# A change to a kernel

A Trainium2 kernel in raw Bass. Each change is traced through the code before it is run; then its result is given, and at the end why.

## The inputs

From the reference program:

~~~python
D_MODEL = 1024
BATCH = 1
SEQ = 512
DEPTH = 1
CTX_LEN = 256
GRID_W = 64
ROPE_BASE = 10000.0
NORM_EPS = 1e-6
DA_HEADS = 4
DA_QK_DIM = 64
DA_V_DIM = 2 * DA_QK_DIM
DA_WIDTH = DA_HEADS * DA_V_DIM
Q_BLOCK = 128
GLA_HEADS = 4
GLA_K_DIM = 64
GLA_V_DIM = 128
GLA_WIDTH = GLA_HEADS * GLA_V_DIM
GLA_GATE_RANK = 16
GLA_GATE_TAU = 16.0
GLA_CHUNK = 64
MIX_WIDTH = DA_WIDTH + GLA_WIDTH
IN_PROJ_SIZES = (DA_HEADS * 2 * DA_QK_DIM, DA_HEADS * 2 * DA_QK_DIM, DA_WIDTH,
                 GLA_HEADS * GLA_K_DIM, GLA_HEADS * GLA_K_DIM, GLA_WIDTH, GLA_WIDTH,
                 GLA_GATE_RANK, GLA_GATE_RANK)
IN_PROJ_DIM = sum(IN_PROJ_SIZES)
N_GROUPS = 4
EXPERTS_PER_GROUP = 8
N_EXPERTS = N_GROUPS * EXPERTS_PER_GROUP
TOP_K = 2
EXPERT_HIDDEN = 512
DISPATCH_BLOCK = 128
DEPTH_2 = 2
N_BRANCHES = 3
NA_HEADS = 8
NA_HEAD_DIM = 64
NA_WIDTH = NA_HEADS * NA_HEAD_DIM
NA_WIN_H = 8
NA_WIN_W = 16
GM_GROUPS = 4
GM_CHUNK = 128
GM_GROUP_DIM = 128
MLA_HEADS = 8
MLA_Q_RANK = 256
def setup_inputs(seed=0):
    out = dict(first_inputs(seed))
    for name, value in second_inputs(seed + 1).items():
        if name != "x":
            out[name + "_2"] = value
    return out
def setup_inputs(seed=0):
    import zlib
    import numpy as np
    out = dict(_drawn_inputs(seed))
    spreads = {}
    factors = {'norm_mix_g': 7.044,
     'norm_ffn_g': 3.747,
     'da_lambda': 8.0,
     'da_subln_g': 8.0,
     'gla_gate_b': 5.829,
     'gla_norm_g': 8.0,
     'router_group_b': 8.0,
     'router_expert_b': 7.042,
     'final_norm_g': 2.71,
     'ctx_2': 3.259,
     'g_norm1_2': 8.0,
     'g_norm2_2': 4.594,
     'na_q_gain_2': 8.0,
     'na_k_gain_2': 8.0,
     'na_rpb_2': 34.104,
     'gm_ln_g_2': 8.0,
     'gm_ln_b_2': 8.0,
     'gm_b_s_2': 8.0,
     'mla_cq_gain_2': 8.0,
     'mla_ckv_gain_2': 8.0,
     'mla_q_gain_2': 8.0,
     'mla_k_gain_2': 8.0}
    for name, (base, spread) in spreads.items():
        noise = np.random.default_rng([zlib.crc32(name.encode()), seed]).standard_normal(out[name].shape)
        drawn = base * np.exp(spread * noise) if base else spread * noise
        out[name] = jnp.asarray(drawn.astype(out[name].dtype))
    for name, factor in factors.items():
        out[name] = (out[name] * factor).astype(out[name].dtype)
    return out
~~~

## The kernel

This version passes the check below. Parts that the changes do not touch are left out, as marked.

~~~python
import math
from contextlib import ExitStack
import numpy as np
import concourse.bass as bass
from concourse import mybir
F32 = mybir.dt.float32
F32R = mybir.dt.float32r
I32 = mybir.dt.int32
U32 = mybir.dt.uint32
ALU = mybir.AluOpType
ACT = mybir.ActivationFunctionType
AX = mybir.AxisListType.X
P = 128
D = 1024
KT = D // P
TL, TC = 4, 2
TA = TL + TC
NTOK = TA * P
# ... lines 19 to 21 left out
BANK = 512
DQ, DK, DV, GQ, GK, GV, GR, LRF, LRB, IN1 = 0, 512, 1024, 1536, 1792, 2048, 2560, 3072, 3088, 3104
NK, NV, CKV, KR, NQ, GU, GMV, CQ, GATES = 0, 512, 1024, 1152, 1184, 1696, 2208, 2720, 2976
PW = IN1
# ... lines 26 to 28 left out
HALF = 4096
C_ID, C_TF, C_TB, C_BLK, C_US, C_CH = 0, 128, 256, 384, 512, 640
C_R1C, C_R1S, C_R2C, C_R2S, C_NM, C_NB = 642, 898, 1154, 1282, 1410, 1474
C_I32, C_E64, C_ONE, C_ROW, C_TA, C_TZ, C_TK, C_N = 1538, 1570, 1602, 1730, 1746, 1874, 2002, 2006
R_C, R_G, R_NAQ, R_NAK, R_BS, R_N, R_MB, R_ALL = 0, 48, 96, 98, 100, 108, 108, 252
def constants():
    c = np.zeros((P, C_N), np.float32)
    i = np.arange(P)
    same = i[:, None] // CHUNK == i[None, :] // CHUNK
# ... lines 38 to 48 left out
    for n, (cc, cs) in ((16, (C_R1C, C_R1S)), (8, (C_R2C, C_R2S))):
# ... lines 50 to 53 left out
        for at, t in ((cc, cos), (cs, sin)):
            c[:, at:at + TL * 4 * n] = t.reshape(TL, P, 4 * n).transpose(1, 0, 2).reshape(P, -1)
    col = i % 64
# ... lines 57 to 63 stand in the diff
    c[:, C_ONE:C_ONE + P] = 1.0
    c[:, C_ROW:C_ROW + 16] = np.arange(16)
    return c
class Plan:
    def __init__(self, n, owners):
        self.mm0, self.own, self.val = n["mm"], owners, []
        for o in owners:
            if o != "-":
                n[o] += 1
            self.val.append(n.get(o, 0))
        n["mm"] += len(owners)
    def done(self, i):
        return self.mm0 + i + 1
def program(nc, I, out):
    ctx = ExitStack()
    with ctx:
        at = {}
# ... lines 81 to 84 left out
        def over(name, base, first, width):
            return nc.alloc_sbuf_tensor_at(name, [P, width], F32R, offset=at[base] + 4 * first)
        def sem(name):
            return ctx.enter_context(nc.semaphore(name))
        ring = sb("ring", [P, 2 * HALF])
        xl = sb("xl", [P, TA, D])
        hT = sb("hT", [P, KT * NTOK])
        pj = sb("pj", [P, TA * PW])
        cst = sb("consts", [P, C_N])
        small = sb("small", [P, 1296])
        Z = sb("Z", [P, 10700])
        ps = ctx.enter_context(nc.psum_tensor("ps", [P, 8 * BANK], F32))
        hT_hi, hT_lo = over("hT_hi", "hT", 0, 6144), over("hT_lo", "pj", 12288, 6144)
        h1_hi, h1_lo = over("h1_hi", "pj", 6144, 6144), over("h1_lo", "xl", 0, 6144)
# ... lines 99 to 105 stand in the diff
            return ps[:, b * BANK:b * BANK + n]
        def C(at, n=P):
            return cst[:, at:at + n]
        ident = C(C_ID)
        cols = small[:, 0:R_ALL]
        modc = small[:, 252:540].rearrange("p (l n) -> p l n", l=3)
        Ac = small[:, 540:636].rearrange("p (l w n k) -> p l w n k", l=3, w=2, n=2)
        st = small[:, 640:1240]
# ... lines 114 to 116 left out
        hTd = nc.dram_tensor("hTd", (P, KT * NTOK), F32, kind="Internal").ap()
# ... lines 118 to 120 left out
        stage_done = sem("stage_done")
        mm_done, evac_a, evac_v = sem("mm_done"), sem("evac_a"), sem("evac_v")
        EV = {"a": evac_a, "v": evac_v}
        slot_in = [sem("slot0_in"), sem("slot1_in")]
        params_in, cols_in, mod_st = sem("params_in"), sem("cols_in"), sem("mod_st")
        modr_in, mod_in = [sem(f"modr{l}_in") for l in range(3)], [sem(f"mod_slot{i}_in") for i in range(6)]
        raw_in, w_hi_ok, w_lo_ok = [sem(f"raw_slot{i}_in") for i in range(4)], sem("w_hi_ok"), sem("w_lo_ok")
        hh_ok, ht_tmp, h1_read, out_read, h1_hi_ok, h1_lo_ok = (sem(x) for x in ("hh_ok", "ht_tmp", "h1_read", "out_read", "h1_hi_ok", "h1_lo_ok"))
        hl_ok, half_used, hh_back = sem("hl_ok"), sem("half_used"), [sem("hh_back_a"), sem("hh_back_v")]
# ... lines 130 to 136 stand in the diff
        x_in = sem("x_in")
        silu_c = sem("silu_c")
        sumsq, var, std, xn_ok = sem("sumsq"), sem("var"), sem("std"), sem("xn_ok")
        s_done, s_free_v = sem("s_done"), sem("s_free_v")
        mx_ok, e_ok, a_ok, t_done = sem("mx_ok"), sem("e_ok"), sem("a_ok"), sem("t_done")
        et_a, et_v, o_done, y_ok = sem("et_a"), sem("et_v"), sem("o_done"), sem("y_ok")
# ... lines 143 to 152 left out
        prm2, rp_ok, rp_in, tb_free, tb_ok = sem("prm2"), sem("rp_ok"), sem("rp_in"), sem("tb_free"), sem("tb_ok")
        tb_in = [sem("tb_in0"), sem("tb_in1")]
        spill, unspill = sem("spill"), sem("unspill")
# ... lines 156 to 160 left out
        def fence(eng, n):
            eng.drain().then_inc(stage_done, 1)
            n["fence"] += 4
            eng.wait_ge(stage_done, n["fence"])
# ... lines 165 to 180 left out
        rows = Z[:, 0:P]
# ... lines 182 to 428 left out
        ALLT, LAT = tuple(range(TA)), tuple(range(TL))
# ... lines 430 to 439 left out
        ET = [Z[:, 6144:6912], Z[:, 6912:7680]]
# ... lines 441 to 476 left out
        def pe_attn(pe, n, heads, units):
            A = Attn(n, heads, units)
# ... lines 479 to 503 left out
                        nc.tensor.matmul(b[:, 0:512], q, kT[u["head"] % 2][rs, 0:512], start=True, stop=True)
                    nc.tensor.matmul(b[:, 512:768], q, kT[u["head"] % 2][rs, 512:768], start=True, stop=True).then_inc(s_done, 1)
# ... lines 506 to 524 left out
            def values(i):
                u = units[i]
                if A.et[i][0] is not None:
                    pe.wait_ge(et_a, A.et[i][0])
                pe.wait_ge(et_v, A.et[i][1])
                if i:
                    pe.wait_ge(y_ok, A.y[i - 1])
                for t in u["keys"]:
                    last = nc.tensor.matmul(bank(6, u["dv"]), ET[i % 2][:, 128 * t:128 * t + 128], u["v"](t),
                                            start=(t == u["keys"][0]), stop=(t == u["keys"][-1]))
                last.then_inc(o_done, 1)
# ... lines 536 to 570 left out
            def exps(i):
                u = units[i]
                k0 = 128 * u["keys"][0]
                for m in range(A.nm):
                    g = A.nm * i + m
                    if i >= A.depth:
                        act.wait_ge(t_done, A.t[i - A.depth][1])
                    act.wait_ge(mx_ok, A.mx[g])
                    E = A.E(i, m)[:, k0:768]
                    src = E if u["bias"] is not None else ps[:, 1024 * (g % 2) + k0:1024 * (g % 2) + 768]
                    act.activation(E, src, ACT.Exp, bias=stat(i, m), scale=1.0 if u["bias"] is not None else u["scale"],
                                   accum_out=stat(i, 2 + m)).then_inc(e_ok, 1)
# ... lines 583 to 598 left out
        def dve_attn(dve, n, heads, units, lam=None, tables=None):
# ... lines 600 to 617 left out
                    nc.vector.tensor_scalar(stat(i, m), stat(i, 6 + m), -1.0 if u["bias"] is not None else -u["scale"],
                                            None, ALU.mult).then_inc(mx_ok, 1)
# ... lines 620 to 661 left out
        def da_spec():
            def src(h):
                return lambda side, t: pjt[:, t, (DK if side == "k" else DQ) + 128 * h:(DK if side == "k" else DQ) + 128 * h + 128]
            heads = [(P, src(h), LAT, None) for h in range(4)]
            units = [dict(head=h, rows=((0, 64), (64, 128)), qt=t, keys=ALLT, bias=None, scale=64 ** -0.5, combine=True,
                          v=lambda kt, h=h: pjt[:, kt, DV + 128 * h:DV + 128 * h + 128], dv=128,
                          y=pjt[:, t, DQ + 128 * h:DQ + 128 * h + 128]) for h in range(4) for t in LAT]
            return heads, units
# ... lines 670 to 683 left out
        def rms_heads(eng, who, n, tiles, view, H, dh, gain, mul=1.0, at=0):
# ... lines 685 to 973 left out
        def plan_turn(n, nk, tiles):
            return Plan(n, "av" * (nk * len(tiles) // 8) if (nk * len(tiles)) % 8 == 0 else "a" * (nk * len(tiles) // 4))
        def pe_turn(pe, n, nk, tiles, src):
            p = plan_turn(n, nk, tiles)
            i = 0
            for t in tiles:
                for k0 in range(0, nk, 4):
                    if i >= 8:
                        pe.wait_ge(EV[p.own[i - 8]], p.val[i - 8])
                    for k in range(4):
                        last = nc.tensor.transpose(bank(i % 8)[:, 128 * k:128 * k + 128], src(k0 + k, t), ident)
                    last.then_inc(mm_done, 1)
                    i += 1
# ... lines 987 to 1316 left out
        TQ = (ALLT, LAT)
        BL2 = [[(NK, NV, ALLT, "a"), (NQ, GU, TQ[l], "a"), (GMV, CQ, TQ[l], "a"), (CQ, GATES, TQ[l], "a"), (CKV, NQ, ALLT, "a"),
                (GU, GMV, TQ[l], "a"), (NV, CKV, ALLT, "a")] for l in range(2)]
        lng, lnb = Z[:, 8588:9100], Z[:, 9100:9612]
        cqg, ckg, qg, kg = Z[:, 9612:9868], Z[:, 9868:9996], Z[:, 9996:10092], Z[:, 10092:10188]
# ... lines 1322 to 1328 stand in the diff
        rpbd = nc.dram_tensor("rpbd", (2, 120, 64 * P), F32, kind="Internal")
        def pool_params2(pool, l):
            for dst, name in ((lng, "gm_ln_g_2"), (lnb, "gm_ln_b_2"), (cqg, "mla_cq_gain_2"), (ckg, "mla_ckv_gain_2"),
                              (qg, "mla_q_gain_2"), (kg, "mla_k_gain_2")):
                pool.dma_start(dst, I[name][l].partition_broadcast(P)).then_inc(prm2, 16)
# ... lines 1334 to 1336 left out
            pool.dma_start(rpt[0:120, 48:79], I["na_rpb_2"][l].rearrange("h r c -> (h r) c")).then_inc(rp_in, 16)
# ... lines 1338 to 1360 stand in the diff
            def __init__(self, n, l):
                self.fp, self.hu = n.get("fp", 0), n.get("hu", 0)
# ... lines 1363 to 1374 left out
        def sp_proj(sp, n, l, rel):
            R = Proj(n, l)
            for x, (j, k0, k1, _) in enumerate(R.pieces):
                c0, c1 = BL2[l][j][:2]
# ... lines 1379 to 1385 left out
        def proj_width(l, R, x):
            j, k0, k1, _ = R.pieces[x]
            return (k1 - k0) * (BL2[l][j][1] - BL2[l][j][0])
        def proj_round(act, n, l, R, x):
# ... lines 1390 to 1394 left out
                act.wait_ge(*R.used[x - 2])
# ... lines 1396 to 1402 stand in the diff
                pool.tensor_tensor(WP[x % 2][1][:, 0:w], raw[x % 2][:, 0:w], WP[x % 2][0][:, 0:w], ALU.subtract).then_inc(w_lo_ok, 1)
        def pe_proj(pe, n, l):
            R = Proj(n, l)
            for x, (j, k0, k1, g0) in enumerate(R.pieces):
                c0, c1, ts, _ = BL2[l][j]
# ... lines 1408 to 1423 left out
        def act_project(act, n, l):
            R = Proj(n, l)
# ... lines 1426 to 1452 left out
        def dve_project(dve, n, l):
# ... lines 1454 to 1494 left out
            dve.wait_ge(evac_a, ends[3])
            rms_heads(dve, "v", n, TQ[l], hv(CQ, 1, 256), 1, 256, cqg)
# ... lines 1497 to 1529 stand in the diff
            p = plan_gm(n, l)
# ... lines 1531 to 1553 left out
        def plan_t(n, pairs):
            return Plan(n, ("av" * len(pairs))[:-(-len(pairs) // 4)])
        def pe_t(pe, n, pairs):
            p = plan_t(n, pairs)
            for i in range(len(p.own)):
                if i >= 8:
                    pe.wait_ge(EV[p.own[i - 8]], p.val[i - 8])
                for j, (src, _) in enumerate(pairs[4 * i:4 * i + 4]):
                    last = nc.tensor.transpose(bank(i % 8)[:, P * j:P * j + P], src, ident)
                last.then_inc(mm_done, 1)
        def each_t(eng, n, who, pairs):
            p = plan_t(n, pairs)
            for i in range(len(p.own)):
                if p.own[i] == who:
                    eng.wait_ge(mm_done, p.done(i))
                    for j, (_, dst) in enumerate(pairs[4 * i:4 * i + 4]):
# ... lines 1570 to 1575 stand in the diff
        def BUQ(l):
            return [(0, 512, TQ[l]), (512, 768, TQ[l])]
        BUKV = [(0, 512, ALLT, "a"), (512, 1024, ALLT, "a")]
# ... lines 1579 to 1593 left out
        def dve_mla_keys(dve, n, l):
            for t in ALLT:
                nc.vector.tensor_copy(kview(t)[:, :, 0:64], pjt[:, t, 0:1024].rearrange("p (h d) -> p h d", h=8)[:, :, 0:64])
                nc.vector.tensor_copy(kview(t)[:, :, 64:96], pjt[:, t, KR:KR + 32].unsqueeze(1).broadcast_to([P, 8, 32]))
            dve.drain()
# ... lines 1599 to 1632 stand in the diff
                        sp.wait_ge(w_lo_ok, p.fp + 2 * j0 + y0 + 1)
                if y < 2:
# ... lines 1635 to 1664 stand in the diff
            nt = len(TQ[l])
            def half(y, k0, b, t):
# ... lines 1667 to 1670 left out
            for j in range(6):
                pe.wait_ge(w_lo_ok, p.fp + 2 * j + 1)
                for t in TQ[l]:
                    if j:
                        pe.wait_ge(evac_a, p.val[2 * (nt * (j - 1) + t)])
                    last = half(0, 0, t, t)
# ... lines 1677 to 1691 stand in the diff
            act.wait_ge(unspill, 32 * (l + 1))
            act.activation(hT_hi[:, 0:3072], hT[:, 0:3072], ACT.Copy).then_inc(hh_back[0], 1)
# ... lines 1694 to 1724 left out
        XM = lambda t: pj[:, D * t:D * t + D]
# ... lines 1726 to 1808 left out
        FH = D * 4 // 512
# ... lines 1810 to 1942 left out
        def WO2(l):
# ... lines 1944 to 1970 stand in the diff
            n["fence"] = f0 + 4 * STAGES2
        def plan_attn(n, heads, units):
            Attn(n, heads, units)
        def pool_layer(pool, n, l):
# ... lines 1975 to 1977 left out
# ... lines 1978 to 1994 stand in the diff
            plan_t(n, acc_pairs(l))
# ... lines 1996 to 2002 left out
        def pe_layer(pe, n, l):
            pe_norm_split(pe, n, TA, 0)
# ... lines 2005 to 2026 stand in the diff
# ... lines 2027 to 2036 left out
        def act_layer(act, n, l):
            act_norm_split(act, n, TA, l + 1, 0)
            fence(act, n)
            act.dma_start(hTd, hT_hi[:, :].bitcast(F32)).then_inc(spill, 16)
# ... lines 2041 to 2051 stand in the diff
            each_lin(act, n, BUKV, "a", act_put)
            rms_heads(act, "a", n, TQ[l], qview, 8, 96, qg)
# ... lines 2054 to 2064 stand in the diff
            load_gate(act, l + 1, 2)
            each_t(act, n, "a", acc_pairs(l))
# ... lines 2067 to 2073 left out
        def dve_layer(dve, n, l):
            dve_norm_split(dve, n, TA, l + 1, 0)
# ... lines 2076 to 2086 stand in the diff
            dve_mla_queries(dve, n, l)
# ... lines 2088 to 2098 stand in the diff
            each_t(dve, n, "v", acc_pairs(l))
# ... lines 2100 to 2107 left out
        block = ctx.enter_context(nc.Block())
# ... lines 2109 to 2112 left out
        def _(sp):
            n, rel = tally(), [0, 0]
# ... lines 2115 to 2132 left out
            plan_route(n)
# ... lines 2134 to 2139 stand in the diff
                sp_layer(sp, n, rel, l)
            F = 4 * NF
            sp.wait_ge(stage_done, F)
# ... lines 2143 to 2145 left out
        def _(pool):
# ... lines 2147 to 2182 left out
            plan_turn(n, KT, LAT)
# ... lines 2184 to 2189 stand in the diff
        def _(pe):
# ... lines 2191 to 2327 left out
~~~

## The check

Each version is built for the chip and then run in the instruction-level simulator with its race detector on. The run must end, and the outputs must be finite and agree with the reference within bounds. A version can fail by a data race, a semaphore race, a deadlock, NaN or inf, wrong values, a read of memory that it has not written, or a refusal by the build. The simulator fills memory that was never written with NaN and refuses most reads of bytes that still belong to an earlier tile.

## Change 1, to the kernel above

~~~diff
--- before.py
+++ after.py
@@ -57,7 +57,7 @@
     c0 = np.clip(col - 8, 0, 48)
     kc = np.arange(64)
     inw = (kc[None] >= c0[:, None]) & (kc[None] < c0[:, None] + 16)
-    c[:, C_NM:C_NM + 64] = inw
+    c[:, C_NM:C_NM + 64] = 8.0 * inw
     c[:, C_NB:C_NB + 64] = np.where(inw, 0.0, NEG)
     c[:, C_I32:C_I32 + 32] = np.arange(32, 0, -1)
     c[:, C_E64:C_E64 + 32] = np.arange(32) * CAP
@@ -99,7 +99,7 @@
         w_hi, w_lo = over("w_hi", "Z", 0, 4096), over("w_lo", "Z", 4096, 4096)
         hm_lo = over("hm_lo", "xl", 0, 6144)
         wp_hi, wp_lo = over("wp_hi", "ring", 4096, 4096), over("wp_lo", "Z", 2048, 4096)
-        wm_hi, wm_lo = over("wm_hi", "pj", 9216, 4096), over("wm_lo", "pj", 13312, 4096)
+        wm_hi, wm_lo = over("wm_hi", "Z", 0, 4096), over("wm_lo", "Z", 4096, 4096)
         hTk = hT[:, :].rearrange("p (k n) -> p k n", k=KT)
         pjt = pj[:, :].rearrange("p (t n) -> p t n", t=TA)
         def bank(b, n=BANK):
@@ -130,7 +130,8 @@
         wr_ok = sem("wr_ok")
         proj_in = [sem("proj_slot0_in"), sem("proj_slot1_in")]
         x_out, x_back = sem("x_out"), sem("x_back")
-        mring_in = [sem(f"merge_slot{i}_in") for i in range(5)]
+        mring_in = [sem(f"merge_slot{i}_in") for i in range(4)]
+        r_ok = sem("r_ok")
         modq_in, modq_T = sem("modq_in"), sem("modq_T")
         mod_done, mod_out, modT_done, modc_ok = sem("mod_done"), sem("mod_out"), sem("modT_done"), sem("modc_ok")
         modb_ok, modd_in, cols_done, cols_ok = sem("modb_ok"), sem("modd_in"), sem("cols_done"), sem("cols_ok")
@@ -1322,7 +1323,7 @@
         wsr = Z[:, 10188:10700].rearrange("p (g q) -> p g q", g=4)
         wsT = Z[:, 8076:8588]
         rpt = Z[:, 7948:8076]
-        tbt = [hT[:, 0:1792], hT[:, 1792:3584]]
+        tbt = [Z[:, 6144:7936], hT[:, 0:1792], hT[:, 1792:3584], Z[:, 6144:7936]]
         Qf = hT[:, 0:4608].rearrange("p (t n) -> p t n", t=TA)
         cqT = Z[:, 0:1536].rearrange("p (k n) -> p k n", k=2)
         ckT = Z[:, 1536:2304].rearrange("p (k n) -> p k n", k=1)
@@ -1338,23 +1339,22 @@
             pool.wait_ge(rp_in, 32 * l + 16)
             pool.dma_start(rpbd.ap()[l].rearrange("r (m n) -> r m n", n=P), rpt[0:120, :].unsqueeze(1).broadcast_to([120, 64, P])).then_inc(rp_in, 16)
             pool.wait_ge(rp_in, 32 * l + 32)
-        def pool_bias(pool, l, pairs):
-            for q in pairs:
-                if q >= 2:
-                    pool.wait_ge(tb_free, 4 * l + q - 1)
-                t4 = tbt[q % 2].rearrange("p (h j c) -> p h j c", h=2, j=14)
-                for h in range(2):
-                    for half in range(2):
-                        off = (l * 120 + (2 * q + h) * 15 + 1 - half) * 64 * P + 63
-                        src = bass.AP(tensor=rpbd, offset=off, ap=[[P - 1, 64], [64 * P, 14], [1, 64]])
-                        pool.dma_start(t4[64 * half:64 * half + 64, h], src).then_inc(tb_in[q % 2], 16)
+        def load_table(pool, l, q):
+            t4 = tbt[q].rearrange("p (h j c) -> p h j c", h=2, j=14)
+            for h in range(2):
+                for half in range(2):
+                    off = (l * 120 + (2 * q + h) * 15 + 1 - half) * 64 * P + 63
+                    src = bass.AP(tensor=rpbd, offset=off, ap=[[P - 1, 64], [64 * P, 14], [1, 64]])
+                    pool.dma_start(t4[64 * half:64 * half + 64, h], src).then_inc(tb_in[q % 2], 16)
+        def make_table(pool, l, q, h):
+            t3 = tbt[q].rearrange("p (h j c) -> p h j c", h=2, j=14)[:, h]
+            if h == 0:
                 pool.wait_ge(tb_in[q % 2], 64 * (2 * l + q // 2 + 1))
-                m = C(C_NM, 64).unsqueeze(1).broadcast_to([P, 28, 64])
-                b = C(C_NB, 64).unsqueeze(1).broadcast_to([P, 28, 64])
-                t3 = tbt[q % 2].rearrange("p (j c) -> p j c", c=64)
-                pool.tensor_tensor(t3, t3, m, ALU.mult)
-                pool.drain()
-                pool.tensor_tensor(t3, t3, b, ALU.add).then_inc(tb_ok, 1)
+            pool.tensor_tensor(t3, t3, C(C_NM, 64).unsqueeze(1).broadcast_to([P, 14, 64]), ALU.mult)
+            pool.drain()
+            last = pool.tensor_tensor(t3, t3, C(C_NB, 64).unsqueeze(1).broadcast_to([P, 14, 64]), ALU.add)
+            if h == 1:
+                last.then_inc(tb_ok, 1)
         raw = [ring[:, 2048 * i:2048 * i + 2048] for i in range(4)]
         WP = [[w[:, 2048 * i:2048 * i + 2048] for w in (wp_hi, wp_lo)] for i in range(2)]
         class Proj:
@@ -1396,7 +1396,10 @@
             act.activation(WP[x % 2][0][:, 0:w], raw[x % 2][:, 0:w], ACT.Copy).then_inc(wr_ok, 1)
         def pool_proj(pool, n, l):
             R = Proj(n, l)
+            load_table(pool, l, 0)
             for x in range(len(R.pieces)):
+                if x in (4, 5):
+                    make_table(pool, l, 0, x - 4)
                 w = proj_width(l, R, x)
                 n["wr"] = n.get("wr", 0) + 1
                 pool.wait_ge(wr_ok, n["wr"])
@@ -1497,33 +1500,263 @@
             dve.drain()
             dve.wait_ge(evac_a, ends[4])
             rms_heads(dve, "v", n, ALLT, hv(CKV, 1, 128), 1, 128, ckg)
+        EBN = [[Z[:, 3072 + 1536 * b + 768 * x:3840 + 1536 * b + 768 * x] for x in range(2)] for b in range(2)]
+        EBN.append([hT[:, 3584 + 768 * x:4352 + 768 * x] for x in range(2)])
+        EBM = [[Z[:, 6144 + 1536 * b + 768 * x:6912 + 1536 * b + 768 * x] for x in range(2)] for b in range(2)]
+        EBM.append([hT[:, 4608 + 768 * x:5376 + 768 * x] for x in range(2)])
+        ETN, ETM = [[ring[:, a0:a0 + 3072].rearrange("p (j k n) -> p j k n", j=3, k=4) for a0 in two] for two in ((5120, 1024), (5120, 2048))]
         def na_spec(l):
-            def src(q):
-                return lambda side, t: pjt[:, t, (NK if side == "k" else NQ) + 128 * q:(NK if side == "k" else NQ) + 128 * q + 128]
-            def gain(side):
-                r = (R_NAK if side == "k" else R_NAQ) + l
-                return cols[:, r:r + 1]
-            def biased(q, h, t):
-                def f(E, b):
-                    nc.vector.scalar_tensor_tensor(E[:, 0:512], b[:, 0:512], 64 ** -0.5,
-                                                   tbt[q % 2][:, 896 * (h % 2) + 64 * (6 - 2 * t):896 * (h % 2) + 64 * (6 - 2 * t) + 512],
-                                                   ALU.mult, ALU.add)
-                    return nc.vector.tensor_scalar(E[:, 512:768], b[:, 512:768], 64 ** -0.5, None, ALU.mult)
-                return f
-            heads = [(P, src(q), TQ[l], gain) for q in range(4)]
-            units = [dict(head=h // 2, rows=((64 * (h % 2), 64 * (h % 2) + 64),), qt=t, keys=ALLT if t < TL else (4, 5),
-                          bias=biased(h // 2, h, t) if t < TL else None, scale=64 ** -0.5, combine=False,
-                          v=lambda kt, h=h: pjt[:, kt, NV + 64 * h:NV + 64 * h + 64], dv=64,
-                          y=pjt[:, t, NQ + 64 * h:NQ + 64 * h + 64]) for h in range(8) for t in TQ[l]]
-            return heads, units
+            return dict(tq=TQ[l], rows=[slice(0, 64), slice(64, 128)], tiled=True, scale=64 ** -0.5, E=EBN, ET=ETN,
+                        prep=[(side, ts) for side in ("k", "q") for ts in (LAT, (4, 5)) if side == "k" or ts[0] in TQ[l]],
+                        src=lambda p, side, t: pjt[:, t, (NK if side == "k" else NQ) + P * p:(NK if side == "k" else NQ) + P * p + P],
+                        gain=lambda side: cols[:, (R_NAK if side == "k" else R_NAQ) + l:(R_NAK if side == "k" else R_NAQ) + l + 1],
+                        kq=lambda p, x, side: Z[:, 1536 * (p % 2) + 768 * (side == "q"):1536 * (p % 2) + 768 * (side == "q") + 768],
+                        bias=lambda p, x, t: tbt[p][:, 896 * x + 64 * (6 - 2 * t):896 * x + 64 * (6 - 2 * t) + 512],
+                        v=lambda p, x, kt: pjt[:, kt, NV + 128 * p + 64 * x:NV + 128 * p + 64 * x + 64],
+                        y=lambda p, t: pjt[:, t:t + 2, NQ + P * p:NQ + P * p + P])
         def mla_spec(l):
-            def src(h):
-                return lambda side, t: pjt[:, t, GMV + 96 * h:GMV + 96 * h + 96] if side == "k" else Qf[:, t, 96 * h:96 * h + 96]
-            heads = [(96, src(h), TQ[l], None) for h in range(8)]
-            units = [dict(head=h, rows=((0, 96),), qt=t, keys=ALLT if t < TL else (4, 5), bias=None, scale=96 ** -0.5, combine=False,
-                          v=lambda kt, h=h: pjt[:, kt, 128 * h + 64:128 * h + 128], dv=64,
-                          y=Qf[:, t, 64 * h:64 * h + 64]) for h in range(8) for t in TQ[l]]
-            return heads, units
+            return dict(tq=TQ[l], rows=[slice(0, 96), slice(0, 96)], tiled=False, scale=96 ** -0.5, E=EBM, ET=ETM,
+                        prep=[(side, ts, x) for x in range(2) for side in ("k", "q") for ts in (LAT, (4, 5)) if side == "k" or ts[0] in TQ[l]],
+                        src=lambda p, side, t, x: (pjt[:, t, GMV + 96 * (2 * p + x):GMV + 96 * (2 * p + x) + 96] if side == "k" else
+                                                   Qf[:, t, 96 * (2 * p + x):96 * (2 * p + x) + 96]),
+                        gain=None,
+                        kq=lambda p, x, side: Z[:, 3072 * (p % 2) + 1536 * x + 768 * (side == "q"):3072 * (p % 2) + 1536 * x + 768 * (side == "q") + 768],
+                        bias=None,
+                        v=lambda p, x, kt: pjt[:, kt, 128 * (2 * p + x) + 64:128 * (2 * p + x) + 128],
+                        y=lambda p, t: pjt[:, t:t + 2, GMV + P * p:GMV + P * p + P])
+        class Pairs:
+            def __init__(self, n, S):
+                self.S = S
+                nq = len(S["tq"])
+                self.ups = [(p, t) for p in range(4) for t in S["tq"]]
+                U = self.U = len(self.ups)
+                base = lambda key, k: n.__setitem__(key, n.get(key, 0) + k) or n[key] - k
+                self.mx0, self.e0, self.a0 = base("mx", 2 * U), base("e", 2 * U), base("acomb", 2 * U)
+                three_ = [3 if S["tiled"] and t < TL else 2 for _, t in self.ups]
+                s0 = base("s", sum(three_))
+                self.s = [s0 + sum(three_[:u + 1]) for u in range(U)]
+                self.r0, self.o0, self.y0 = base("r", U), base("o", U // 2), base("y", U // 2)
+                self.steps = [[("P", 0) + w for w in S["prep"]]]
+                self.vs = [[]]
+                per = -(-len(S["prep"]) // nq)
+                for i in range(U + 4):
+                    p, j = i // nq + 1, i % nq
+                    c = [("P", p) + w for w in S["prep"][per * j:per * j + per]] if p < 4 else []
+                    u = i - 2
+                    if 0 <= u < U:
+                        c += [("T", u, j) for j in ((0, 1, 2) if self.ups[u][1] < TL else (2,))]
+                    self.steps.append(c)
+                    g = (i - 4) // 2
+                    kts = () if i < 4 or g >= U // 2 else (0, 1, 2, 3, 4, 5) if self.ups[2 * g][1] < TL else (4, 5)
+                    h = len(kts) // 2
+                    self.vs.append([(g, kt) for kt in (kts[:h] if i % 2 == 0 else kts[h:])])
+                self.chunks = [c for st_ in self.steps for c in st_]
+                K = len(self.chunks)
+                self.t0 = base("t", K)
+                at0 = {0: n.get("eta", 0), 1: n.get("etv", 0)}
+                self.et, self.ready, self.last = [], {}, {}
+                for ci, c in enumerate(self.chunks):
+                    at0[ci % 2] += 1
+                    self.et.append(at0[ci % 2])
+                    if c[0] == "P":
+                        self.ready[c[1]] = (at0[0], at0[1])
+                        self.last_prep = ci
+                    else:
+                        self.ready["g", c[1] // 2] = (at0[0], at0[1])
+                        self.last[c[1]] = ci
+                n["eta"], n["etv"] = at0[0], at0[1]
+                self.first, ci = [], 0
+                for st_ in self.steps:
+                    self.first.append(ci)
+                    ci += len(st_)
+            def region(self, u, x):
+                b = 1536 * (u % 2)
+                if self.ups[u][1] < TL:
+                    return ps[:, b + 768 * x:b + 768 * x + 768]
+                return ps[:, b + 512 + 512 * x:b + 768 + 512 * x]
+            def weights(self, u, x):
+                E = self.S["E"][u % 3][x]
+                return E if self.ups[u][1] < TL else E[:, 512:768] if x == 0 else E[:, 0:256]
+            def key(self, u, x, kt):
+                E = self.S["E"][u % 3][x]
+                at_ = 128 * kt if x == 0 else 128 * (kt - 4) if kt >= 4 else 256 + 128 * kt
+                return E[:, at_:at_ + 128]
+            def block(self, g, x, kt):
+                return self.S["ET"][g % 2][:, x, kt, :] if kt < 4 else self.S["ET"][g % 2][:, 2, 2 * x + kt - 4, :]
+            def target(self, c):
+                if c[0] == "P":
+                    p, side, ts = c[1:4]
+                    x = c[4] if len(c) > 4 else 0
+                    rows_ = slice(0, P) if self.S["tiled"] else self.S["rows"][x]
+                    return (self.S["kq"](p, x, side)[rows_, P * ts[0]:P * ts[-1] + P], bank(6, P * len(ts))[rows_, :],
+                            None if self.S["gain"] is None else self.S["gain"](side))
+                _, u, j = c
+                t = self.ups[u][1]
+                return self.S["ET"][u // 2 % 2][:, j, :, P * (t % 2):P * (t % 2) + P], bank(6).rearrange("p (k n) -> p k n", k=4), None
+        def stat2(u, k, x=None):
+            at_ = 100 + 16 * (u % 4) + 2 * k
+            return st[:, at_:at_ + 2] if x is None else st[:, at_ + x:at_ + x + 1]
+        def pe_pairs(pe, n, S):
+            A = Pairs(n, S)
+            def scores(u):
+                p, t = A.ups[u]
+                pe.wait_ge(et_a, A.ready[p][0])
+                pe.wait_ge(et_v, A.ready[p][1])
+                if u >= 2:
+                    pe.wait_ge(e_ok, A.e0 + 2 * (u - 2) + 2)
+                b = 1536 * (u % 2)
+                order = ((0, 512, 4), (1, 1024, 0), (0, 0, 0), (1, 768, 4)) if S["tiled"] else ((0, 512, 4), (1, 768, 4), (0, 0, 0), (1, 1024, 0))
+                for x, at_, k0 in order:
+                    if t >= TL and k0 == 0:
+                        continue
+                    w = 512 if k0 == 0 else 256
+                    if t >= TL and x == 1:
+                        at_ = 1024
+                    rs = S["rows"][x]
+                    if S["tiled"] and (x, k0) == (1, 4) and t < TL:
+                        pe.wait_ge(s_done, A.s[u] - 2)
+                    last = nc.tensor.matmul(ps[:, b + at_:b + at_ + w], S["kq"](p, x, "q")[rs, P * t:P * t + P],
+                                            S["kq"](p, x, "k")[rs, P * k0:P * k0 + w], start=True, stop=True)
+                    if t >= TL or (x, k0) in (((0, 4), (0, 0), (1, 4)) if S["tiled"] else ((0, 0), (1, 0))):
+                        last.then_inc(s_done, 1)
+            def chunk(ci):
+                c = A.chunks[ci]
+                if ci >= 1:
+                    pe.wait_ge(et_v if ci % 2 == 0 else et_a, A.et[ci - 1])
+                if c[0] == "P":
+                    _, b, _ = A.target(c)
+                    for i, t in enumerate(c[3]):
+                        last = nc.tensor.transpose(b[:, P * i:P * i + P], S["src"](c[1], c[2], t, *c[4:]), ident)
+                else:
+                    _, u, j = c
+                    pe.wait_ge(a_ok, A.a0 + 2 * u + (j + 1 if j < 2 else 2))
+                    for i in range(4):
+                        x, kt = (j, i) if j < 2 else (i // 2, 4 + i % 2)
+                        last = nc.tensor.transpose(bank(6)[:, P * i:P * i + P], A.key(u, x, kt), ident)
+                last.then_inc(t_done, 1)
+            def values(g, kt):
+                p, t = A.ups[2 * g]
+                first = kt == (0 if t < TL else 4)
+                if first:
+                    pe.wait_ge(et_a, A.ready["g", g][0])
+                    pe.wait_ge(et_v, A.ready["g", g][1])
+                    if g >= 1:
+                        pe.wait_ge(y_ok, A.y0 + g)
+                for x in range(2):
+                    last = nc.tensor.matmul(bank(7, 256)[64 * x:64 * x + 64, :], S["v"](p, x, kt),
+                                            A.block(g, x, kt), start=first, stop=kt == 5)
+                if kt == 5:
+                    last.then_inc(o_done, 1)
+            for i, cs in enumerate(A.steps):
+                if 1 <= i <= A.U:
+                    scores(i - 1)
+                vs = list(A.vs[i])
+                for j in range(len(cs)):
+                    chunk(A.first[i] + j)
+                    if vs:
+                        values(*vs.pop(0))
+                for v in vs:
+                    values(*v)
+        def chunk_out(eng, A, ci, who):
+            c = A.chunks[ci]
+            dst, src, gain = A.target(c)
+            if c[0] == "T" and c[1] >= 4:
+                eng.wait_ge(o_done, A.o0 + c[1] // 2 - 1)
+            eng.wait_ge(t_done, A.t0 + ci + 1)
+            if who == "a":
+                nc.scalar.activation(dst, src, ACT.Copy, **({} if gain is None else {"scale": gain})).then_inc(et_a, 1)
+            elif gain is None:
+                nc.vector.tensor_copy(dst, src).then_inc(et_v, 1)
+            else:
+                nc.vector.tensor_scalar(dst, src, gain, None, ALU.mult).then_inc(et_v, 1)
+        def act_pairs(act, n, S):
+            A = Pairs(n, S)
+            def exps(u, x):
+                act.wait_ge(mx_ok, A.mx0 + 2 * u + 2)
+                if u >= 3:
+                    act.wait_ge(t_done, A.t0 + A.last[u - 3] + 1)
+                r, E = A.region(u, x), A.weights(u, x)
+                bias = stat2(u, 0, x)
+                if S["bias"] is not None and A.ups[u][1] < TL:
+                    c0, l0 = (512, 0) if x == 0 else (0, 256)
+                    act.activation(E[:, c0:c0 + 256], r[:, c0:c0 + 256], ACT.Exp, bias=bias, scale=S["scale"], accum_out=stat2(u, 2, x))
+                    act.activation(E[:, l0:l0 + 512], E[:, l0:l0 + 512], ACT.Exp, bias=bias, scale=S["scale"],
+                                   accum_out=stat2(u, 1, x)).then_inc(e_ok, 1)
+                else:
+                    act.activation(E, r, ACT.Exp, bias=bias, scale=S["scale"], accum_out=stat2(u, 1, x)).then_inc(e_ok, 1)
+            for i, cs in enumerate(A.steps):
+                mine = [A.first[i] + j for j in range(len(cs)) if (A.first[i] + j) % 2 == 0]
+                for j in range(max(len(mine), 2)):
+                    if j < len(mine):
+                        chunk_out(act, A, mine[j], "a")
+                    if j < 2 and 0 <= i - 2 < A.U:
+                        exps(i - 2, j)
+                if A.vs[i] and A.vs[i][-1][1] == 5:
+                    g = A.vs[i][-1][0]
+                    act.wait_ge(o_done, A.o0 + g + 1)
+                    act.activation(S["y"](*A.ups[2 * g]), bank(7, 256).rearrange("p (k n) -> p k n", k=2),
+                                   ACT.Copy).then_inc(y_ok, 1)
+        def dve_pairs(dve, n, S, tables=None):
+            A = Pairs(n, S)
+            def maxima(u, x):
+                p, t = A.ups[u]
+                dve.wait_ge(s_done, A.s[u] - (0 if S["tiled"] else 1 - x))
+                if u >= 4:
+                    dve.wait_ge(a_ok, A.a0 + 2 * (u - 4) + 2)
+                r, E = A.region(u, x), A.weights(u, x)
+                if S["bias"] is not None and t < TL:
+                    c0, l0 = (512, 0) if x == 0 else (0, 256)
+                    nc.vector.reduce_max(stat2(u, 5, x), r[:, c0:c0 + 256], AX)
+                    dve.wait_ge(tb_ok, tables + p + 1)
+                    if u >= 3:
+                        dve.wait_ge(t_done, A.t0 + A.last[u - 3] + 1)
+                    dve.drain()
+                    nc.vector.tensor_tensor_reduce(E[:, l0:l0 + 512], r[:, l0:l0 + 512], S["bias"](p, x, t), 1.0, stat2(u, 5, x),
+                                                   ALU.add, ALU.max, stat2(u, 6, x))
+                else:
+                    nc.vector.reduce_max(stat2(u, 6, x), r, AX)
+                dve.drain()
+                nc.vector.tensor_scalar(stat2(u, 0, x), stat2(u, 6, x), -S["scale"], None, ALU.mult).then_inc(mx_ok, 1)
+                if tables is not None and x == 1 and (u + 1 == A.U or A.ups[u + 1][0] != p):
+                    dve.drain().then_inc(tb_free, 1)
+            def sums(u):
+                dve.wait_ge(e_ok, A.e0 + 2 * u + 2)
+                tot = stat2(u, 1)
+                if S["bias"] is not None and A.ups[u][1] < TL:
+                    tot = stat2(u, 3)
+                    nc.vector.tensor_tensor(tot, stat2(u, 1), stat2(u, 2), ALU.add)
+                    dve.drain()
+                nc.vector.reciprocal(stat2(u, 4), tot).then_inc(r_ok, 1)
+            for i, cs in enumerate(A.steps):
+                mine = [A.first[i] + j for j in range(len(cs)) if (A.first[i] + j) % 2 == 1]
+                for j in range(max(len(mine), 2)):
+                    if j < len(mine):
+                        chunk_out(dve, A, mine[j], "v")
+                    if j < 2 and 0 <= i - 1 < A.U:
+                        maxima(i - 1, j)
+                if 0 <= i - 2 < A.U:
+                    sums(i - 2)
+        def pool_pairs(pool, n, S, l):
+            A = Pairs(n, S)
+            nq = len(S["tq"])
+            if S["bias"] is not None:
+                load_table(pool, l, 1)
+                load_table(pool, l, 2)
+            for u in range(A.U):
+                if S["bias"] is not None:
+                    if u in (1, 2):
+                        make_table(pool, l, 1, u - 1)
+                    if u in (4, 5):
+                        make_table(pool, l, 2, u - 4)
+                    if u == nq + 1:
+                        pool.wait_ge(tb_free, 4 * l + 1)
+                        load_table(pool, l, 3)
+                    if u in (nq + 3, nq + 4):
+                        make_table(pool, l, 3, u - nq - 3)
+                pool.wait_ge(r_ok, A.r0 + u + 1)
+                for x in range(2):
+                    E = A.weights(u, x)
+                    pool.tensor_scalar(E, E, stat2(u, 4, x), 1.0, ALU.mult, ALU.mult).then_inc(a_ok, 1)
         def plan_gm(n, l):
             return Plan(n, "a" + "v" * len(TQ[l]))
         def pe_gm(pe, n, l):
@@ -1570,6 +1803,8 @@
                         b = bank(i % 8)[:, P * j:P * j + P]
                         last = nc.scalar.activation(dst, b, ACT.Copy) if who == "a" else nc.vector.tensor_copy(dst, b)
                     last.then_inc(EV[who], 1)
+        gu_src = lambda k, t: pjt[:, t, GU + P * k:GU + P * k + P]
+        gu_dst = lambda k0, t: pjt[:, t, GU:GU + 512].rearrange("p (k n) -> p k n", k=4)
         def cqkv_pairs(l):
             return ([(pjt[:, t, CQ + P * k:CQ + P * k + P], cqT[:, k, P * t:P * t + P]) for t in TQ[l] for k in range(2)]
                     + [(pjt[:, t, CKV:CKV + P], ckT[:, 0, P * t:P * t + P]) for t in ALLT])
@@ -1599,34 +1834,28 @@
             rms_heads(dve, "v", n, ALLT, kview, 8, 96, kg)
             dve.drain()
             rope_heads(dve, kview, 2048)
-        yT = [Z[:, 0:3072].rearrange("p (k n) -> p k n", k=4), Z[:, 3072:6144].rearrange("p (k n) -> p k n", k=4),
-              pj[:, 0:3072].rearrange("p (k n) -> p k n", k=4)]
-        acc = pj[:, 3072:3072 + TA * D].rearrange("p (t n) -> p t n", t=TA)
-        def nagm_pairs(l):
-            return [(pjt[:, t, c + P * k:c + P * k + P], yT[b][:, k, P * t:P * t + P])
-                    for t in TQ[l] for b, c in ((0, NQ), (1, GU)) for k in range(4)]
-        def mla_pairs(l):
-            return [(Qf[:, t, P * k:P * k + P], yT[2][:, k, P * t:P * t + P]) for t in TQ[l] for k in range(4)]
-        sg = [Z[:, 6144:6656], Z[:, 6656:7168]]
-        mtmp = [Z[:, 7168:7680], Z[:, 7680:8192]]
+        YB = lambda b, k, t: pjt[:, t, (NQ, GU, GMV)[b] + P * k:(NQ, GU, GMV)[b] + P * k + P]
+        acc = pjt[:, :, 0:D]
+        sg = [Z[:, 8192:8704], Z[:, 8704:9216]]
+        mtmp = [Z[:, 9216:9728], Z[:, 9728:10240]]
         WO = ("na_w_o_2", "gm_w_o_2", "mla_w_o_2")
         def plan_merge(n, l):
             return Plan(n, "av" * (6 * len(TQ[l])))
-        mring = [ring[:, 2048 * i:2048 * i + 2048] for i in range(4)] + [Z[:, 8192:10240]]
+        mring = raw
         WM2 = [[w[:, 2048 * i:2048 * i + 2048].rearrange("p (k n) -> p k n", n=512) for w in (wm_hi, wm_lo)] for i in range(2)]
         def merge_counts(n, l):
             p = plan_merge(n, l)
             p.fp, p.hu = n.get("fp", 0), n.get("hu", 0)
             n["fp"], n["hu"] = p.fp + 12, p.hu + 6
             return p
-        def sp_merge(sp, n, rel, l):
+        def sp_merge(sp, n, rel, l, f0):
             p = merge_counts(n, l)
             nt = len(TQ[l])
             for x in range(18):
                 j, y = x // 3, x % 3
                 nb, b = j // 3, j % 3
-                if x >= 5:
-                    j0, y0 = (x - 5) // 3, (x - 5) % 3
+                if x >= 4:
+                    j0, y0 = (x - 4) // 3, (x - 4) % 3
                     if y0 == 2:
                         sp.wait_ge(mm_done, p.done(2 * nt * (j0 + 1) - 1))
                     else:
@@ -1635,30 +1864,33 @@
                     w = I["w_in_2"][l][512 * y:512 * y + 512, GATES + D * b + 512 * nb:GATES + D * b + 512 * nb + 512]
                 else:
                     w = I[WO[b]][l][:, 512 * nb:512 * nb + 512]
-                if x < 4 and rel[x // 2]:
-                    sp.wait_ge(mm_done, rel[x // 2])
-                sp.dma_start(mring[x % 5].rearrange("p (k n) -> p k n", n=512), w.rearrange("(k p) n -> p k n", p=P)).then_inc(mring_in[x % 5], 16)
+                if x == 0:
+                    sp.wait_ge(mm_done, rel[0])
+                if x == 1:
+                    sp.wait_ge(stage_done, f0 + 4 * 9)
+                    sp.dma_start(hT[:, 4608:6144], hTd[:, 4608:6144]).then_inc(unspill, 16)
+                sp.dma_start(mring[x % 4].rearrange("p (k n) -> p k n", n=512), w.rearrange("(k p) n -> p k n", p=P)).then_inc(mring_in[x % 4], 16)
             rel[0] = rel[1] = p.done(12 * nt - 1)
         def mring_value(l, x):
-            return 16 * ((4 if x % 5 < 3 else 3) * l + x // 5 + 1)
+            return 16 * ((5 if x % 4 < 2 else 4) * l + x // 4 + 1)
         def merge_round(act, p, l, j, y):
             if j == 6:
                 return
             x = 3 * j + y
-            act.wait_ge(mring_in[x % 5], mring_value(l, x))
+            act.wait_ge(mring_in[x % 4], mring_value(l, x))
             if j:
                 if y == 0:
                     act.wait_ge(half_used, p.hu + j)
                 else:
                     act.wait_ge(mm_done, p.done(2 * len(TQ[l]) * j - 2))
-            act.activation(wm_hi[:, 2048 * y:2048 * y + 2048], mring[x % 5], ACT.Copy).then_inc(wr_ok, 1)
+            act.activation(wm_hi[:, 2048 * y:2048 * y + 2048], mring[x % 4], ACT.Copy).then_inc(wr_ok, 1)
         def pool_merge(pool, n, l):
             merge_counts(n, l)
             for j in range(6):
                 for y in range(2):
                     n["wr"] += 1
                     pool.wait_ge(wr_ok, n["wr"])
-                    pool.tensor_tensor(wm_lo[:, 2048 * y:2048 * y + 2048], mring[(3 * j + y) % 5], wm_hi[:, 2048 * y:2048 * y + 2048],
+                    pool.tensor_tensor(wm_lo[:, 2048 * y:2048 * y + 2048], mring[(3 * j + y) % 4], wm_hi[:, 2048 * y:2048 * y + 2048],
                                        ALU.subtract).then_inc(w_lo_ok, 1)
         def pe_merge(pe, n, l):
             p = merge_counts(n, l)
@@ -1677,15 +1909,15 @@
                 last.then_inc(half_used, 1)
                 pe.wait_ge(w_lo_ok, p.fp + 2 * j + 2)
                 x = 3 * j + 2
-                pe.wait_ge(mring_in[x % 5], mring_value(l, x))
-                w = mring[x % 5]
+                pe.wait_ge(mring_in[x % 4], mring_value(l, x))
+                w = mring[x % 4]
                 for t in TQ[l]:
                     u = nt * j + t
                     half(1, 4, t, t).then_inc(mm_done, 1)
                     if u >= 2:
                         pe.wait_ge(evac_v, p.val[2 * (u - 2) + 1])
                     for k in range(4):
-                        last = nc.tensor.matmul(bank(6 + u % 2), yT[j % 3][:, k, P * t:P * t + P], w[:, 512 * k:512 * k + 512], start=(k == 0), stop=(k == 3))
+                        last = nc.tensor.matmul(bank(6 + u % 2), YB(j % 3, k, t), w[:, 512 * k:512 * k + 512], start=(k == 0), stop=(k == 3))
                     last.then_inc(mm_done, 1)
         def act_merge(act, n, l):
             p = merge_counts(n, l)
@@ -1944,27 +2176,24 @@
             return [(0, 512, TQ[l], "v"), (512, 1024, TQ[l], "v")]
         def acc_pairs(l):
             return [(acc[:, t, P * k:P * k + P], hTk[:, k, P * t:P * t + P]) for t in TQ[l] for k in range(KT)]
-        STAGES2 = 16
+        STAGES2 = 14
         def sp_layer(sp, n, rel, l):
             f0 = n["fence"]
             plan_split(n, TA)
             sp_proj(sp, n, l, rel)
-            plan_attn(n, *na_spec(l))
+            Pairs(n, na_spec(l))
             plan_gm(n, l)
             plan_t(n, cqkv_pairs(l))
+            plan_turn(n, 4, TQ[l])
             sp_lin(sp, n, rel, I["mla_w_uq_2"][l], BUQ(l))
             sp_lin(sp, n, rel, I["mla_w_ukv_2"][l], BUKV)
-            plan_attn(n, *mla_spec(l))
-            plan_t(n, nagm_pairs(l))
-            plan_t(n, mla_pairs(l))
-            sp.wait_ge(stage_done, f0 + 4 * 9)
-            sp.dma_start(hT[:, 4608:6144], hTd[:, 4608:6144]).then_inc(unspill, 16)
-            sp.wait_ge(stage_done, f0 + 4 * 11)
+            A = Pairs(n, mla_spec(l))
+            sp.wait_ge(t_done, A.t0 + A.last_prep + 1)
             sp.dma_start(hT[:, 0:4608], hTd[:, 0:4608]).then_inc(unspill, 16)
-            sp_merge(sp, n, rel, l)
+            sp_merge(sp, n, rel, l, f0)
             plan_t(n, acc_pairs(l))
             sp_lin(sp, n, rel, I["w_out_2"][l], WO2(l))
-            sp.wait_ge(stage_done, f0 + 4 * 12)
+            sp.wait_ge(stage_done, f0 + 4 * 10)
             sp.dma_start(xl[:, :, :].rearrange("p t d -> p (t d)"), xspill).then_inc(x_back, 16)
             plan_split(n, len(TQ[l]))
             sp_ffn(sp, n, rel, l)
@@ -1978,17 +2207,15 @@
             pool_proj(pool, n, l)
             fence(pool, n)
             pool.wait_ge(spill, 16 * (l + 1))
-            pool_bias(pool, l, (0, 1))
-            pool_bias(pool, l, (2, 3))
-            for _ in range(8):
+            pool_pairs(pool, n, na_spec(l), l)
+            for _ in range(6):
                 fence(pool, n)
             plan_gm(n, l)
             plan_t(n, cqkv_pairs(l))
+            plan_turn(n, 4, TQ[l])
             plan_lin(n, BUQ(l))
             plan_lin(n, BUKV)
-            plan_t(n, nagm_pairs(l))
-            plan_t(n, mla_pairs(l))
-            p = merge_counts(n, l)
+            pool_pairs(pool, n, mla_spec(l), l)
             fence(pool, n)
             pool_merge(pool, n, l)
             fence(pool, n)
@@ -2005,22 +2232,21 @@
             fence(pe, n)
             pe_proj(pe, n, l)
             fence(pe, n)
-            pe_attn(pe, n, *na_spec(l))
+            pe_pairs(pe, n, na_spec(l))
             fence(pe, n)
             pe_gm(pe, n, l)
             fence(pe, n)
             pe_t(pe, n, cqkv_pairs(l))
+            pe.wait_ge(evac_a, n["a"])
+            pe.wait_ge(evac_v, n["v"])
+            pe_turn(pe, n, 4, TQ[l], gu_src)
             fence(pe, n)
             pe_lin(pe, n, BUQ(l), q_lhs)
             fence(pe, n)
             pe_lin(pe, n, BUKV, kv_lhs)
             fence(pe, n)
             fence(pe, n)
-            pe_attn(pe, n, *mla_spec(l))
-            fence(pe, n)
-            pe_t(pe, n, nagm_pairs(l))
-            fence(pe, n)
-            pe_t(pe, n, mla_pairs(l))
+            pe_pairs(pe, n, mla_spec(l))
             fence(pe, n)
             for s in hh_back:
                 pe.wait_ge(s, l + 1)
@@ -2041,11 +2267,12 @@
             act_project(act, n, l)
             act.wait_ge(spill, 16 * (l + 1))
             fence(act, n)
-            act_attn(act, n, *na_spec(l))
+            act_pairs(act, n, na_spec(l))
             fence(act, n)
             act_gm(act, n, l)
             fence(act, n)
             each_t(act, n, "a", cqkv_pairs(l))
+            each_turn(act, n, "a", 4, TQ[l], gu_dst)
             fence(act, n)
             each_lin(act, n, BUQ(l), "a", act_q)
             fence(act, n)
@@ -2054,11 +2281,7 @@
             fence(act, n)
             rms_heads(act, "a", n, ALLT, kview, 8, 96, kg)
             fence(act, n)
-            act_attn(act, n, *mla_spec(l))
-            fence(act, n)
-            each_t(act, n, "a", nagm_pairs(l))
-            fence(act, n)
-            each_t(act, n, "a", mla_pairs(l))
+            act_pairs(act, n, mla_spec(l))
             fence(act, n)
             act_merge(act, n, l)
             fence(act, n)
@@ -2076,11 +2299,12 @@
             fence(dve, n)
             dve_project(dve, n, l)
             fence(dve, n)
-            dve_attn(dve, n, *na_spec(l), tables=4 * l)
+            dve_pairs(dve, n, na_spec(l), tables=4 * l)
             fence(dve, n)
             dve_gm(dve, n, l)
             fence(dve, n)
             each_t(dve, n, "v", cqkv_pairs(l))
+            each_turn(dve, n, "v", 4, TQ[l], gu_dst)
             fence(dve, n)
             each_lin(dve, n, BUQ(l), "v", dve_q)
             fence(dve, n)
@@ -2088,11 +2312,7 @@
             fence(dve, n)
             dve_mla_keys(dve, n, l)
             fence(dve, n)
-            dve_attn(dve, n, *mla_spec(l))
-            fence(dve, n)
-            each_t(dve, n, "v", nagm_pairs(l))
-            fence(dve, n)
-            each_t(dve, n, "v", mla_pairs(l))
+            dve_pairs(dve, n, mla_spec(l))
             fence(dve, n)
             dve_merge(dve, n, l)
             fence(dve, n)
@@ -2134,6 +2354,7 @@
             sp.wait_ge(stage_done, 4 * 13)
             sp_moe(sp)
             n["fence"] = 4 * 16
+            plan_attn(n, *da_spec())
             sp.wait_ge(stage_done, 4 * 16)
             sp.dma_start(xl[:, TL:TA, :], I["ctx_2"][0].rearrange("(t p) d -> p t d", p=P)).then_inc(x_in, 16)
             for l in range(2):
@@ -2184,6 +2405,7 @@
             plan_lin(n, WO1)
             plan_norm(n, TL)
             plan_route(n)
+            plan_attn(n, *da_spec())
             for l in range(2):
                 pool_layer(pool, n, l)
         @block.tensor
~~~

### Trace

1. Hunks in order.
 - `C_NM` becomes `8.0 * inw`.
 - `wm_hi`/`wm_lo` move from `pj` to Z[0:8192].
 - `mring_in` drops to four; `r_ok` is new.
 - `tbt` gets four entries, 0 and 3 both at Z[6144:7936], 1 and 2 in hT.
 - `pool_bias` splits into `load_table`/`make_table`; table 0 moves into `pool_proj`.
 - NA and MLA attention become `Pairs` programs: scores in banks 0-2 and 3-5, bank 6 for transposes, bank 7 for values, buffers in Z, hT and ring.
 - A GU turn follows the cqkv transposes; `yT` gives way to `YB`, `acc` to `pjt[:, :, 0:D]`.
 - The merge ring has four slots.
 - `STAGES2` is 14, with fences and unspills moved.
 - `plan_attn(n, *da_spec())` joins SP and Pool.

2. Does the table keep the values? The old biased score was `s * 64 ** -0.5 + b`. Now `r + table` is formed and the exponential takes `scale=S["scale"]` = 1/8. 8b/8 = b, and the mask becomes NEG/8. NEG is left out, but any ordinary large mask survives. The maximum over biased latent scores and raw context scores uses the same raw units, and `-S["scale"]` scales it. The values agree.

3. Table semaphores, layer 0. Table 0 takes tb_in[0] to 64; table 2 is loaded in `pool_pairs` after table 0's wait, to 128. Tables 1 and 3 take tb_in[1] to 64 and 128, and load 3 follows make 1 and `tb_free >= 4*l + 1`. Layer 1 begins at 192 = `64 * (2*1 + 0 + 1)`. `tb_ok` rises in the order 0, 1, 2, 3, as `tables + p + 1` expects. With nq = 4 table 3 is ready at u = 8, before pair 3 at u = 12. Each `make_table` drains between its multiply and add, and both touch the same partitions per core.

4. Who else holds Z[6144:7936] during projection? `wp_lo` is Z[2048:6144], `rpt` starts at 7948, `wsT` at 8076. The scratch of `rms_heads` in the project stage is left out, so that point stays unseen.

5. NA memory. `kq` takes Z[0:3072], EBN[0:2] Z[3072:6144], EBN[2] hT[3584:5120], tables hT[0:3584]. All hT writes follow `wait_ge(spill, ...)` on Act before its fence, or on Pool directly. ETN takes ring[5120:8192] and ring[1024:4096]. Can SP's early `sp_lin` prefetch hit these? UQ has two k tiles: 2*512 = 1024 columns for the first piece, 512 for the second. Half slots starting at 0 and 4096 give [4096:5120] for the first piece and [0:512] for the second. Both miss ETN.

6. MLA memory. `kq` spans Z[0:6144]; EBM Z[6144:9216] and hT[4608:6144]; Qf is hT[0:4608]. `qg`, `kg` lie above 9996. The early unspill of hT[0:4608] waits `A.t0 + A.last_prep + 1`, after the last Qf transpose, since matmuls complete in order. The other piece waits fence 9. Together 32 per layer, as `32 * (l + 1)` requires. ETM is ring[2048:8192]; merge piece 0 enters ring[0:2048] behind `rel[0]`, and piece 1 waits fence 9.

7. PSUM in NA. For unit 0: (0,512) in bank 1, (1,1024) in bank 2, (0,0) in bank 0, (1,768) in bank 1. Heads 0 and 1 use different row tiles, and the Trainium skill's PSUM page warns that row tiles must not write one bank together. Before (1,768) stands `pe.wait_ge(s_done, A.s[u] - 2)`, the increment on (0,512), the first of three. VectorE waits all three. In MLA x=0 waits one increment, issued with (0,0); the remaining write is in bank 2, while VectorE reads banks 0 and 1. ScalarE waits both maxima. No two engines meet. Bank 7's two writers sit on partitions 0-63 and 64-127, separate quadrants, so their start flags do not clear each other.

8. Layouts. Head 1's region begins at 768 with context first, then latents at 1024; `key` gives `128 * (kt - 4)` and `256 + 128 * kt`. For a context unit the weights are E[512:768] and E[0:256], agreeing with `key`. Chunk j=2 stores index i = 2x + kt - 4, as `block` reads. Values produce [2 x 64 features, 256 tokens], written to two tiles at NQ+P*p or GMV+P*p, exactly `YB`.

9. Does MLA's y overwrite unread keys? Pair 1 writes GMV[128:256], heads 1 and 2, while pair 1's heads 2 and 3 were transposed during pair 0. Pair 3 writes [384:512], heads 4 and 5, long transposed. The write waits `o_done`, later in TensorE order.

10. Schedule, trips 1, 7 and last. Step 1 scores unit 0 and VectorE takes its maxima; step 2 exponentials, sums, then Pool's scaling; step 3 transposes unit 0. At step 7 TensorE scores unit 6 (e_ok of unit 4, Act step 6), transposes unit 4 into ET[0] after `o_done` of group 0 from step 6, and group 1's values wait `y_ok` of group 0, at the end of Act step 6. E reuse waits `t_done` of `last[u-3]` on both writers; statistics reuse waits `a_ok` of u-4. U = 24 gives a final values index of g = (27-4)//2 = 11. Each wait points backwards, so no cycle appears. Prep of pair p ends by step p*nq, one before its first score.

11. Counters. `Pairs` continues keys `t`, `acomb`, `mx` and the rest; SP and Pool now also pass through the DA plan, otherwise their `t0` or `a0` would lag. The key names in `Attn` are left out. `r_ok` is counted alike by VectorE and Pool from Pairs alone, as far as printed.

12. Merge ring. 18 pieces over four slots give 5, 5, 4, 4; `5 if x % 4 < 2 else 4` matches. Reuse of slot x-4 waits the Pool subtraction or the last values matmul of that piece. `wm` in Z[0:8192] misses `sg` at 8192 and `mtmp` at 9216. `acc` columns 0:1024 miss NQ at 1184, so `YB` survives.

13. GU turn. The waits on `n["a"]` and `n["v"]` free the banks, then 6 or 4 batches of four blocks go back in place, each read before it is overwritten. SP and Pool count it through `plan_turn`. The body of `each_turn` is left out.

14. Fences: TensorE has 1 norm, 2 project, 3 NA, 4 GM, 5 turn, 6 UQ, 7 UKV, 8 empty, 9 MLA, 10 merge. Pool's six between NA and MLA make 3 to 8. SP's 9 and 10 match, and two removed gives 14. `NF` is left out.

15. Operands. `tensor_tensor_reduce` reads one PSUM and one SBUF tensor, within VectorE's limit of one PSUM input, with drained pointer statistics; the argument order it expects is not printed. Pool touches SBUF only.

16. Nothing printed fails. The riskiest new access is head 1's bank-1 score write beside head 0's, closed by `pe.wait_ge(s_done, A.s[u] - 2)`. Remaining doubt lies in the unseen project scratch, `NF` and the reduce call. The forecast is that the version passes.

Verdict before the run: it passes the check (chance of passing: 69 in 100).

### Result

The version passed the check. It also gave the right result on a Trainium2 chip.

## Why change 1 passed

A near version failed with a data race:

~~~text
PsumBankConflict: PSUM bank conflict (core 0): PE WRITE(ps) and the earlier PE WRITE(ps) both use PSUM bank 1, partitions 0-31, and nothing orders them: the earlier instruction is PE instruction #3478 and engine PE is only synchronized with PE instructions through #3477. PSUM collision: two Tensor Engine matmuls from different row tiles (stationary operands at SBUF partitions 0 and 64, tiling mode 64x128) write the same PSUM bank quadrant (partitions 0-127 and 0-127) without ordering. The PE array runs different row tiles of one tiling mode concurrently; on trn2 this is NRT error 1004 (PSUM_COLLISION) at 4 or more fp32 columns per matmul and silently wrong sums at 1-2 columns.
[cut]
~~~

From that version to this one (the hunks that bear on the fault; 2 others are left out):

~~~diff
--- before.py
+++ after.py
@@ -1532,5 +1532,8 @@
                 U = self.U = len(self.ups)
                 base = lambda key, k: n.__setitem__(key, n.get(key, 0) + k) or n[key] - k
-                self.s0, self.mx0, self.e0, self.a0 = base("s", 2 * U), base("mx", 2 * U), base("e", 2 * U), base("acomb", 2 * U)
+                self.mx0, self.e0, self.a0 = base("mx", 2 * U), base("e", 2 * U), base("acomb", 2 * U)
+                three_ = [3 if S["tiled"] and t < TL else 2 for _, t in self.ups]
+                s0 = base("s", sum(three_))
+                self.s = [s0 + sum(three_[:u + 1]) for u in range(U)]
                 self.r0, self.o0, self.y0 = base("r", U), base("o", U // 2), base("y", U // 2)
                 self.steps = [[("P", 0) + w for w in S["prep"]]]
@@ -1611,7 +1614,9 @@
                         at_ = 1024
                     rs = S["rows"][x]
+                    if S["tiled"] and (x, k0) == (1, 4) and t < TL:
+                        pe.wait_ge(s_done, A.s[u] - 2)
                     last = nc.tensor.matmul(ps[:, b + at_:b + at_ + w], S["kq"](p, x, "q")[rs, P * t:P * t + P],
                                             S["kq"](p, x, "k")[rs, P * k0:P * k0 + w], start=True, stop=True)
-                    if t >= TL or (x, k0) in (((0, 0), (1, 4)) if S["tiled"] else ((0, 4), (1, 0))):
+                    if t >= TL or (x, k0) in (((0, 4), (0, 0), (1, 4)) if S["tiled"] else ((0, 0), (1, 0))):
                         last.then_inc(s_done, 1)
             def chunk(ci):
@@ -1696,5 +1701,5 @@
             def maxima(u, x):
                 p, t = A.ups[u]
-                dve.wait_ge(s_done, A.s0 + 2 * u + (2 if S["tiled"] else x + 1))
+                dve.wait_ge(s_done, A.s[u] - (0 if S["tiled"] else 1 - x))
                 if u >= 4:
                     dve.wait_ge(a_ok, A.a0 + 2 * (u - 4) + 2)
~~~

The place most easily broken is bank 1 in the NA score step. Head 0 writes columns 512 to 767 from rows 0-63, head 1 writes 768 to 1023 from rows 64-127: two row tiles, one PSUM bank. The Trainium skill's PSUM page and the message give the same rule: different row tiles of one tiling mode may not write one bank quadrant unordered. The message adds that the array runs such row tiles concurrently, so issue order on TensorE does not order them. For a latent unit, `three_` gives three increments, the first on head 0's (0, 4) matmul. `pe.wait_ge(s_done, A.s[u] - 2)` before head 1's (1, 4) matmul therefore waits for that first increment: with `A.s[u]` = base + 3, the wait is base + 1.

The near version had two increments per latent NA unit, none on (0, 4), and no wait there. Its message names stationary partitions 0 and 64, mode 64x128 and bank 1, which fits only this pair of writes among the printed NA scores; likely #3478 is head 0's (0, 4) matmul of an even unit. VectorE's wait moved to `A.s[u]` with the new count. Context units need no such wait: head 1 goes to column 1024, another bank.

The trace in hindsight. The forecast was right. Step 7 decided it: it found the two row tiles in bank 1, and closed them by `A.s[u] - 2`, the increment on (0,512), the first of three. The near version's message confirms that this was the real risk. The numbers recounted include 192 for layer 1's first table wait, final group 11, ring counts 5, 5, 4, 4 and fence 9. Steps 2, 4, 11, 13, 14 and 15 rested partly on left-out lines: `NEG`, the project scratch, `Attn`'s keys, `each_turn`, `NF` and the argument order of the reduce call. The passing run settles these doubts for this check.

To carry over. When two heads on different 64-row tiles write scores into one PSUM bank, look for a completion wait between the two matmuls, and recount every consumer's semaphore value after adding the increment it needs.
